# Two-layer transformer with adaptive modulation, grouped-query attention and latent attention

A Trainium2 kernel in Tile, and a series of changes to it. Each change is traced through the code, then its result is given.

The kernel runs two layers over 256 latent and 256 context tokens. In each layer it projects normalised and modulated activations, attends with grouped-query and latent heads, and adds gated output projections to the residual. Matmul operands are split into a high and a low F32R part, and `mm3` accumulates three products in a PSUM bank; ScalarE, VectorE and GpSimd evacuate, normalise and rotate, and most large tiles share the 14 slots of tag `blk`. The modulation vectors come from generators held in `self.bg`, advanced by `bg_step` and drained by `bg_flush`, so their position in the trace depends on when they are stepped. Tile derives semaphores and slot releases from that trace order, and `issue_after` adds some issue edges.

## The inputs

The reference program's inputs, by name, type and shape:

~~~text
x: float32 [1, 256, 2048]
c: float32 [1, 2048]
ctx: float32 [1, 256, 2048]
c_ctx: float32 [2048]
w_ada: float32 [2, 2048, 6144]
b_ada: float32 [2, 6144]
norm_g: float32 [2, 2048]
w_in: float32 [2, 2048, 4672]
q_gain: float32 [2, 128]
k_gain: float32 [2, 128]
cq_gain: float32 [2, 512]
ckv_gain: float32 [2, 512]
w_uq: float32 [2, 512, 1536]
w_ukv: float32 [2, 512, 2048]
w_out: float32 [2, 2048, 2048]
final_g: float32 [2048]
~~~

## The kernel

This version passes the check below. Parts that the changes do not touch are left out, as marked.

~~~python
from contextlib import ExitStack, nullcontext
from itertools import islice
import numpy as np
import concourse.bass as bass
import concourse.tile as tile
from concourse import mybir
F32 = mybir.dt.float32
F32R = mybir.dt.float32r
BF16 = mybir.dt.bfloat16
AF = mybir.ActivationFunctionType
ALU = mybir.AluOpType
AX = mybir.AxisListType
PSUM = bass.MemoryType.PSUM
DRAM = bass.MemoryType.DRAM
P = 128
D = 2048
KT = D // P
DEPTH = 2
EPS = 1e-6
LAT, CTX = (0, 1), (2, 3)
ALL = (0, 1, 2, 3)
C_KV, C_Q, C_GA, C_CQ, C_CKV, C_GM = 1024, 0, 1536, 2560, 3072, 3648
K_ID, K_SEL, K_MC, K_MS, K_N = 0, 128, 132, 260, 388
V_QG, V_KG, V_NG, V_BSH, V_BSC, V_BG, V_N = 0, 128, 256, 272, 288, 304, 320
NB_BLK, NB_RAW, NB_HI, NB_LO, NB_RAD = 14, 4, 3, 2, 2
NB_PT, NB_P, NB_TMP = 2, 3, 4
NB_ACC, NB_ATT = 4, 4
MV = 1
SH, SL = 1, 2
XQ, W0, LC, XO = 4, 1, 4, 0
OB, BB, MX = 2, 0, 0
EV, HS, PN, TW, CO = 2, 0, 0, 0, 0
BG4 = 0.0
FP = "11101110"
POOL_LO = 4
NG = 2
BG0, BG1, BG2 = 1.1, 0.9, 0.3
BGS = 4.1
BG3 = 0.5
TCKW = {"schedule_with_timeline_sim": True}
def fr(ap):
    return ap.bitcast(F32)
class Net:
    def __init__(self, ctx, tc, a):
        self.tc, self.nc, self.a = tc, tc.nc, a
        ep = lambda name, **kw: ctx.enter_context(tc.tile_pool(name=name, **kw))
# ... lines 47 to 55 left out
        self.sums, self.ada_l1 = {}, False
        self.bg_rate = 0.0
        self.bg_due = 0.0
        self.nlo = self.nw = 0
        self.start = True
        self.ra = self.order = None
        self.fast = False
    def nm(self, s):
        self.n += 1
        return f"{s}_{self.n}"
    def blk(self, s, dt=F32):
        return self.bp.tile([P, 2048], dt, tag="blk", name=self.nm(s))
    def tmp(self, s="tmp"):
        return self.tp.tile([P, 512], F32, tag="tmp", name=self.nm(s), bufs=NB_TMP)
    def sm(self, *shape):
        n = int(np.prod(shape))
        t = self.sp.tile([P, 16], F32, tag="sm", name=self.nm("sm"))[:, :n]
        if len(shape) == 2:
            t = t.rearrange("p (a b) -> p a b", a=shape[0])
        return t
    def bank(self, tag):
        bufs = {"acc": NB_ACC, "att": NB_ATT}[tag]
        return self.ps.tile([P, 512], F32, tag=tag, name=self.nm(tag), bufs=bufs)
    def raw(self, src, k, w, tag="raw"):
        t = self.wp.tile([P, 1024], F32, tag=tag, name=self.nm(tag), bufs=NB_RAW if tag == "raw" else NB_RAD)
        v = t[:, : k * w].rearrange("p (k n) -> p k n", k=k)
        after = self.ra if self.start else self.last if tag == "rad" else None
        with self.tc.issue_after(after.ins) if after else nullcontext():
            i = self.nc.sync.dma_start(out=v, in_=src.rearrange("(k p) n -> p k n", p=P))
        if tag == "raw":
            self.last = i
        return t, v
    def behind(self, on=True):
        return self.tc.issue_after(self.last.ins) if on else nullcontext()
    def wtile(self, src, k, w):
# ... lines 91 to 93 left out
        h = self.wp.tile([P, 1024], F32R, tag="hi", name=self.nm("hi"))[:, : k * w]
        lo = self.wp.tile([P, 1024], F32R, tag="lo", name=self.nm("lo"), bufs=NB_LO)[:, : k * w]
# ... lines 96 to 112 left out
    def bg_step(self):
        while self.bg:
            try:
                next(self.bg[0])
                return
            except StopIteration:
                self.bg.pop(0)
    def bg_flush(self, n=0):
        while len(self.bg) > n:
            self.bg_step()
    def mm3(self, out, lhs, rhs, first, last):
        (ah, al), (bh, bl) = lhs, rhs
        mm = self.nc.tensor.matmul
        mm(out, lhsT=ah, rhs=bh, start=first, stop=False)
        mm(out, lhsT=al, rhs=bh, start=False, stop=False)
        return mm(out, lhsT=ah, rhs=bl, start=False, stop=last)
    def split(self, hi, lo, src):
        self.nc.scalar.copy(hi, src)
        self.nc.vector.tensor_tensor(out=lo, in0=src, in1=fr(hi), op=ALU.subtract)
    def rsqrt(self, out, ss, n, d):
        shape = list(ss.shape)
        t = self.sm(*shape[1:])
        self.nc.gpsimd.tensor_scalar(out=t, in0=ss, scalar1=d / n, scalar2=EPS * d, op0=ALU.mult, op1=ALU.add)
        h = self.nhalf[:, : int(np.prod(shape[1:]))]
        if len(shape) == 3:
            h = h.rearrange("p (a b) -> p a b", a=shape[1])
        self.nc.gpsimd.tensor_tensor(out=out, in0=t, in1=h, op=ALU.pow)
    def setup(self):
        nc, a = self.nc, self.a
        cv = self.cp.tile([P, KT, 2], F32, name="cv")
        nc.sync.dma_start(out=cv, in_=a["cv"])
        self.nhalf = self.cp.tile([P, 16], F32, name="nhalf")
        nc.gpsimd.memset(self.nhalf, -0.5)
        self.scp = self.cp.tile([P, KT, 34], F32, name="scp")
        nc.gpsimd.memset(self.scp, 0.0)
        nc.scalar.activation(self.scp[:, :, 2:4], cv, AF.Silu)
    def constants(self):
        nc, a = self.nc, self.a
        k = self.cp.tile([P, K_N], F32, name="k")
# ... lines 152 to 157 left out
        for l in range(DEPTH):
            self.vec.append(self.cp.tile([P, V_N], F32, name=f"vec{l}"))
            self.mod.append([self.cp.tile([P, KT, 2], F32, name=f"mod{l}{j}") for j in range(2)])
            self.gate_d.append(self.dp.tile([2, D], F32, name=f"gate_d{l}"))
        self.y_d = [self.dp.tile([P, 4, 512], F32, name=f"y_d{c}") for c in range(2)]
        self.xres = self.dp.tile([2 * P, D], F32, name="xres")
    def ada_store(self, l, kind, f, c0):
        nc = self.nc
        k0, n = c0 // P, f.shape[1]
        wide = lambda o: self.vec[l][:, o + k0 : o + k0 + n].unsqueeze(2).broadcast_to([P, n, 2])
        out = self.mod[l][kind][:, k0 : k0 + n, :]
        nc.vector.tensor_tensor(out=out, in0=f, in1=wide(V_BSC if kind else V_BSH), op=ALU.add)
        if kind:
            nc.vector.scalar_tensor_tensor(out=out, in0=out, scalar=1.0, in1=wide(V_NG), op0=ALU.add, op1=ALU.mult)
# ... lines 172 to 175 left out
        def load(kind, m):
            r = self.blk("ra").rearrange("p (k n) -> p k n", k=n)
            wa = self.a["w_ada0"][m * P : (m + n) * P, kind * D + c0 : kind * D + c0 + w]
            self.ra = nc.sync.dma_start(out=r, in_=wa.rearrange("(k p) n -> p k n", p=P))
            return r
# ... lines 181 to 209 left out
    def cb_tile(self):
        return self.tp.tile([P, 2, 1024], F32, tag="cb", name=self.nm("cb"), bufs=1)
    def ada_half(self, half, work):
        nc = self.nc
        cb = self.cb_tile()
        hs = slice(half * 1024, half * 1024 + 1024)
        with self.behind():
            nc.sync.dma_start(out=cb, in_=self.a["cr"][:, hs].partition_broadcast(P))
        nc.scalar.activation(cb, cb, AF.Silu)
        for l, kind, vs in work:
            if (l, kind) not in self.sums:
                self.sums[l, kind] = [self.cp.tile([P, KT, len(vs)], F32, name=self.nm("as"), tag=f"as{kind}{h}") for h in range(2)]
            out = self.sums[l, kind][half]
            r0 = (0 if l == 0 else D + kind * D)
            for k in range(KT):
                r = self.raw(self.a["w_adaT"][r0 + k * P : r0 + (k + 1) * P, hs], 1, 1024, "rad")[1][:, 0, :]
                for v in vs:
                    o = out[:, k, v : v + 1]
                    for i in range(NG):
                        cs = slice(i * 1024 // NG, (i + 1) * 1024 // NG)
                        junk = self.tp.tile([P, 1024 // NG], BF16, tag="junk", name=self.nm("junk"), bufs=1)
                        nc.vector.tensor_tensor_reduce(
                            out=junk, in0=r[:, cs], in1=cb[:, v, cs], scale=1.0, scalar=o if i else 0.0, op0=ALU.mult, op1=ALU.add, accum_out=o
                        )
                yield
    def ada_done(self, l, kind):
        nc = self.nc
        s0, s1 = self.sums[l, kind]
        nv = s0.shape[2]
        nc.vector.tensor_tensor(out=s0, in0=s0, in1=s1, op=ALU.add)
        if kind < 2:
            self.ada_store(l, kind, s0, 0)
            return
        g = self.tmp("g")[:, : nv * KT].rearrange("p (v k) -> p v k", v=nv)
        b = self.vec[l][:, V_BG : V_BG + KT].unsqueeze(1).broadcast_to([P, nv, KT])
        nc.vector.tensor_tensor(out=g, in0=s0.rearrange("p k v -> p v k"), in1=b, op=ALU.add)
        ps = self.bank("att")[: nv * KT, :P]
        nc.tensor.transpose(ps, g.rearrange("p v k -> p (v k)"), self.ident)
        o = self.tmp("gr")[: nv * KT, :P]
        nc.vector.tensor_copy(o, ps)
        nc.sync.dma_start(out=self.gate_d[l].rearrange("v (k p) -> (v k) p", p=P)[: nv * KT, :], in_=o)
    def ada_rest(self):
        b, m = (0, 1), [(1, 1, (0, 1)), (1, 0, (0, 1))]
        yield from self.ada_half(0, [(0, 2, b)])
        yield from self.ada_half(1, [(0, 2, b)])
        self.ada_done(0, 2)
        with self.behind():
            self.nc.sync.dma_start(out=self.vec[1], in_=self.a["vecs"][1])
        yield from self.ada_half(1, m)
        yield from self.ada_half(0, m)
        self.ada_done(1, 1)
        self.ada_done(1, 0)
        self.ada_l1 = True
        yield from self.ada_half(0, [(1, 2, (0,))])
        yield from self.ada_half(1, [(1, 2, (0,))])
        self.ada_done(1, 2)
    def ssq(self, x, out):
        for i in range(4):
            self.ssq1(x[:, i * 512 : (i + 1) * 512], out[:, i : i + 1])
    def ssq1(self, x, out):
        self.nc.scalar.activation(self.tmp("junk"), x, AF.Square, accum_out=out)
    def xnorm(self, x, ss4):
        nc = self.nc
        ss, r = self.sm(1), self.sm(1)
        nc.vector.tensor_reduce(out=ss, in_=ss4, axis=AX.X, op=ALU.add)
        self.rsqrt(r, ss, D, 1.0)
        nc.vector.tensor_scalar(out=x, in0=x, scalar1=r, scalar2=None, op0=ALU.mult)
    def mod_part(self, l, k0, s, src, f):
        hi, lo = self.hT[k0 // 4]
        cs = slice(s * 256, s * 256 + 256)
        n = src.shape[1]
        for i in range(n):
            shift, scale = (self.mod[l][j][:, k0 + i, s : s + 1] for j in range(2))
            if l == 0 or i < MV:
                self.nc.vector.tensor_scalar(out=f[:, i, :], in0=src[:, i, :], scalar1=scale, scalar2=shift, op0=ALU.mult, op1=ALU.add)
            else:
                self.nc.scalar.activation(f[:, i, :], src[:, i, :], AF.Identity, bias=shift, scale=scale)
        j = k0 % 4
        self.split(hi[:, j : j + n, cs], lo[:, j : j + n, cs], f)
    def xT_pair(self, k0, xs):
        b = self.bank("att").rearrange("p (k t) -> p k t", k=2)
        for k in range(2):
            for t in range(2):
                self.nc.tensor.transpose(b[:, k, t * P : (t + 1) * P], xs[t][:, (k0 + k) * P : (k0 + k + 1) * P], self.ident)
        return b
    def norm_stream(self, l, s, xs):
        for k0 in range(0, KT, 2):
            b = self.xT_pair(k0, xs)
            self.mod_part(l, k0, s, b, self.tp.tile([P, 2, 256], F32, tag="p", name=self.nm("f"), bufs=NB_P))
    def h(self, kt, c):
        hi, lo = self.hT[kt // 4]
        return hi[:, kt % 4, c], lo[:, kt % 4, c]
# ... lines 302 to 344 left out
    def evac_into(self, dst, mode):
        nc = self.nc
        def f(t, ps):
            o = dst(t)
            if mode == "add":
                nc.vector.tensor_tensor(out=o, in0=ps, in1=o, op=ALU.add)
            elif t % EV:
                nc.scalar.copy(o, ps)
            else:
                nc.vector.tensor_copy(o, ps)
        return f
# ... lines 356 to 372 left out
    def tables(self, l):
        nc = self.nc
        out = []
        cs = self.tmp("cs").rearrange("p (t c) -> p t c", t=4)
        nc.sync.dma_start(out=cs, in_=self.a["rope"])
        for o in (V_QG, V_KG):
            g = self.vec[l][:, o : o + P]
            gc = self.cp.tile([P, 2, P], F32, name=self.nm("gc"), tag=f"gc{o}")
            gs = self.cp.tile([P, 2, P], F32, name=self.nm("gs"), tag=f"gs{o}")
            nc.gpsimd.tensor_tensor(out=gc, in0=cs[:, 0:2, :], in1=g.unsqueeze(1).broadcast_to([P, 2, P]), op=ALU.mult)
            for w in range(2):
                nc.gpsimd.tensor_tensor(
                    out=gs[:, :, w * 64 : w * 64 + 64],
                    in0=cs[:, 2:4, w * 64 : w * 64 + 64],
                    in1=g[:, (1 - w) * 64 : (2 - w) * 64].unsqueeze(1).broadcast_to([P, 2, 64]),
                    op=ALU.mult,
                )
            out.append((gc, gs, g))
        return out
# ... lines 392 to 403 left out
    def gain_rope(self, x, heads, t, tab):
        gc, gs, g = tab
        if t in LAT:
            self.rope(x, heads, 64, gc[:, t, :], gs[:, t, :], x)
        else:
            v = x.rearrange("p (h c) -> p h c", h=heads)
            self.nc.gpsimd.tensor_tensor(out=v, in0=v, in1=g.unsqueeze(1).broadcast_to([P, heads, P]), op=ALU.mult)
    def transposed(self, x, n, hi, lo):
        b = self.bank("att")[:, : n * P].rearrange("p (n t) -> p n t", n=n)
        for i in range(n):
            self.nc.tensor.transpose(b[:, i, :], x[:, i * P : (i + 1) * P], self.ident)
        self.split(hi, lo, b)
    def post_q(self, acc, c, t, qT):
        x = acc[:, t, :]
        self.head_ss(x, 4, self.scq[:, t, 4 * c : 4 * c + 4], P, float(P))
        self.gain_rope(x, 4, t, self.tab[0])
        ts = slice(t * P, t * P + P)
        self.transposed(x, 4, qT[0][:, :, ts], qT[1][:, :, ts])
    def post_kv(self, acc, t):
        nc = self.nc
        x = acc[:, t, 0:256]
        r = self.sm(2)
        self.head_ss(x, 2, r, P, 1.0)
        v = x.rearrange("p (h c) -> p h c", h=2)
        nc.vector.tensor_tensor(out=v, in0=v, in1=r.unsqueeze(2).broadcast_to([P, 2, P]), op=ALU.mult)
        self.gain_rope(x, 2, t, self.tab[1])
        ts = slice(t * P, t * P + P)
        self.transposed(x, 2, self.kT[:, 0, :, ts], self.kT[:, 1, :, ts])
        self.split(self.v[:, 0, t, :], self.v[:, 1, t, :], acc[:, t, 256:512])
    def lat_ss(self, x, out, d):
        ss = self.sm(1)
        self.ssq1(x, ss)
        self.rsqrt(out, ss, 512, d)
    def post_cq(self, acc, t, cqT):
        x = acc[:, t, :]
        self.lat_ss(x, self.scm[:, t : t + 1], 192.0)
        self.nc.gpsimd.tensor_tensor(out=x, in0=x, in1=self.lg, op=ALU.mult)
        ts = slice(t * P, t * P + P)
        self.transposed(x, 4, cqT[0][:, :, ts], cqT[1][:, :, ts])
    def post_ckv(self, acc, kr, t, ckvT):
        nc = self.nc
        x = acc[:, t, :]
        r = self.sm(1)
        self.lat_ss(x, r, 1.0)
        nc.vector.scalar_tensor_tensor(out=x, in0=x, scalar=r, in1=self.lg, op0=ALU.mult, op1=ALU.mult)
        ts = slice(t * P, t * P + P)
        self.transposed(x, 4, ckvT[0][:, :, ts], ckvT[1][:, :, ts])
        parts = (kr[:, t, :],)
        if t in LAT:
            parts = self.rope(kr[:, t, :], 1, 32, self.cos_m[:, t, :], self.sin_m[:, t, :], None)
        b = self.bank("att")[:, :P]
        nc.tensor.transpose(b, self.twice(parts, 0, 1), self.ident)
        kr_hi, kr_lh = self.krT[:, 0, ts], self.krT[:, 1, ts]
        nc.scalar.copy(kr_hi[0:64], b[0:64])
        nc.scalar.copy(kr_lh[64:128], b[64:128])
        nc.vector.tensor_tensor(out=kr_lh[0:64], in0=b[0:64], in1=fr(kr_hi[0:64]), op=ALU.subtract)
    def softmax(self, s, score, sc, mixed):
        nc = self.nc
        ks = slice(0, 512) if s == 0 else slice(256, 512)
        nk = ks.stop - ks.start
        l, nb = self.sm(2), self.sm(2)
        pr, banks = [], []
        for j in range(2):
            if s == 0 or j == 0:
                b = self.bank("att")
                t = self.tp.tile([P, 512], F32, tag="p", name=self.nm("p"), bufs=NB_P)
            c = slice(0, 512) if s == 0 else slice(j * nk, j * nk + nk)
            banks.append(b[:, c])
            pr.append(t[:, c])
            qs = slice((2 * s + j) * P, (2 * s + j + 1) * P)
            for i, (q, k) in enumerate(score):
                with self.after(mixed):
                    self.order = nc.tensor.matmul(banks[j], lhsT=q[:, qs], rhs=k[:, ks], start=i == 0, stop=i == len(score) - 1)
        groups = ((0,), (1,)) if s == 0 else ((0, 1),)
        for js in groups:
            c = slice(js[0], js[-1] + 1)
            v = banks[js[0]].unsqueeze(1) if s == 0 else b.rearrange("p (a k) -> p a k", a=2)
            nc.vector.tensor_reduce(out=nb[:, c], in_=v, axis=AX.X, op=ALU.max)
            nc.vector.scalar_tensor_tensor(out=nb[:, c], in0=nb[:, c], scalar=-1.0, in1=sc[:, c], op0=ALU.mult, op1=ALU.mult)
            for j in js:
                nc.scalar.activation(pr[j], banks[j], AF.Exp, bias=nb[:, j : j + 1], scale=sc[:, j : j + 1], accum_out=l[:, j : j + 1])
            nc.vector.reciprocal(l[:, c], l[:, c])
            for j in js:
                if PN == 0 or PN == 1 and j == 0:
                    nc.gpsimd.tensor_scalar(out=pr[j], in0=pr[j], scalar1=l[:, j : j + 1], scalar2=1.0, op0=ALU.mult, op1=ALU.mult)
                else:
                    nc.scalar.activation(pr[j], pr[j], AF.Copy, scale=l[:, j : j + 1])
        return pr
    def mix(self, s, pr, vh, y):
        nc = self.nc
        kts = (0, 1, 2, 3) if s == 0 else (2, 3)
        pts = []
        for i in range(0, len(kts), 2):
            b = self.bank("acc" if BB & self.where else "att").rearrange("p (k t) -> p k t", k=2)
            for k in range(2):
                for j in range(2):
                    nc.tensor.transpose(b[:, k, j * P : (j + 1) * P], pr[j][:, (i + k) * P : (i + k + 1) * P], self.ident)
            pt = [self.tp.tile([P, 2, 256], F32R, tag=f"pt{z}", name=self.nm("pt"), bufs=NB_PT) for z in range(2)]
            self.split(pt[0], pt[1], b)
            pts += [(pt[0][:, k, :], pt[1][:, k, :]) for k in range(2)]
        o = self.bank("acc" if OB & self.where else "att")[:, :256]
        for i, kt in enumerate(kts):
            self.order = self.mm3(o, vh(kt), pts[i], i == 0, i == len(kts) - 1)
        yo = y[:, s * 256 : s * 256 + 256]
        nc.vector.tensor_tensor(out=yo, in0=o, in1=yo, op=ALU.mult)
        return self.order
    def attend(self, units, fill=None, prev=None, last=True):
        step = lambda: next(fill, None) if fill else None
        mixed = None
        self.where = 2 if fill and not last else 4 if fill else 1
        for i, u in enumerate(units + [None] * last):
            cur = (u, self.softmax(*u[:3], mixed)) if u else None
            if FP[2 * i % 8] == "1":
                step()
            if prev:
                (s, _, _, vh, y), pr = prev
                m = self.mix(s, pr, vh, y)
                mixed = m if MX & (1 if not fill else 2) else None
                if FP[(2 * i + 1) % 8] == "1":
                    step()
# ... lines 524 to 526 left out
    def three(a, b):
        return [(a[0], b[0]), (a[1], b[0]), (a[0], b[1])]
    def gqa_heads(self, c, qT, g, streams):
        vh = lambda kt: (self.v[:, 0, kt, c * P : (c + 1) * P], self.v[:, 1, kt, c * P : (c + 1) * P])
        units = []
        for i in range(4):
            score = self.three([z[:, i, :] for z in qT], [self.kT[:, z, c, :] for z in range(2)])
            for s in streams:
                units.append((s, score, self.scq[:, 2 * s : 2 * s + 2, 4 * c + i], vh, g[:, i, :]))
        self.attend(units)
    def twice(self, parts, h0, n):
        x = self.tmp("tw")[:, : n * P]
        v = x.rearrange("p (h w c) -> p h w c", h=n, w=2)
        ins = [z[:, h0 * 64 : (h0 + n) * 64].rearrange("p (h c) -> p h c", h=n).unsqueeze(2).broadcast_to([P, n, 2, 64]) for z in parts]
        if len(ins) == 2:
            self.nc.gpsimd.tensor_tensor(out=v, in0=ins[0], in1=ins[1], op=ALU.add)
        else:
            (self.nc.scalar.copy if TW else self.nc.vector.tensor_copy)(v, ins[0])
        return x
# ... lines 546 to 578 left out
    def mla_pair(self, l, p, nq):
# ... lines 580 to 606 left out
        return (kn, vm, qn), steps()
    def after(self, i):
        return self.tc.issue_after(i.ins) if i else nullcontext()
    def mla_heads(self, p, kvq, g, streams, *fill):
        kn, vm, qn = kvq
        units = []
        for i in range(2):
            score = self.three([qn[:, z, i, :] for z in range(2)], [kn[:, z, i, :] for z in range(2)])
            qr = self.qrT[p // 2][:, 2 * (p % 2) + i, :]
            score += [(qr[0:64], self.krT[0:64, 0, :]), (qr, self.krT[:, 1, :])]
            vh = lambda kt, i=i: (vm[:, 0, kt, i * P : (i + 1) * P], vm[:, 1, kt, i * P : (i + 1) * P])
            for s in streams[::-1] if CO else streams:
                units.append((s, score, self.scm[:, 2 * s : 2 * s + 2], vh, g[:, 2 * (p % 2) + i, :]))
        return self.attend(units, *fill)
    def split_y(self, g):
        hi, lo = self.pairT("y")
        for i in range(4):
            self.split(hi[:, i, :], lo[:, i, :], g[:, i, :])
        return hi, lo
    def split_y2(self, ga, gb):
        hi, lo = self.pairT("y")
        r = []
        for z, g in ((0, ga), (1, gb)):
            hl = [w.rearrange("p n t -> p (n t)")[:, z * 1024 : z * 1024 + 1024].rearrange("p (n t) -> p n t", n=4) for w in (hi, lo)]
            for i in range(4):
                self.split(hl[0][:, i, :], hl[1][:, i, :], g[:, i, :])
            r.append(hl)
        return r
    def out_proj(self, *args):
        for _ in self.out_steps(*args):
            pass
    def out_steps(self, l, c, heads, ys, ts, xs, done=None, apart=False):
# ... lines 639 to 641 left out
        for s in sorted({t // 2 for t in ts}):
            gt = self.tmp("gt")
            nc.sync.dma_start(out=gt, in_=self.gate_d[l][s, c * 512 : (c + 1) * 512].partition_broadcast(P))
            gates[s] = gt
        h0s = list(range(heads[0], heads[1], 2))
        order = [(h0, t) for h0 in h0s for t in ts]
        if apart:
            order = [z for z in order if z[0] < h0s[-2]] + [(h0, t) for t in ts for h0 in h0s[-2:]]
        banks, w, last = {}, {}, None
        for h0, t in order:
            if h0 not in w:
                w[h0] = self.wtile(wo[h0 * P : (h0 + 2) * P, c * 512 : (c + 1) * 512], 2, 512)
            wh, wl = w[h0]
            if h0 == heads[0]:
                banks[t] = self.bank("acc")
            tsl = slice(t * P, t * P + P)
            with self.after(last):
                for k in range(2):
                    h = h0 + k
                    yh, yl = ys[h // 4]
                    mm = self.mm3(
                        banks[t],
                        (yh[:, h % 4, tsl], yl[:, h % 4, tsl]),
                        (wh[:, k, :], wl[:, k, :]),
                        h == heads[0],
                        h == heads[1] - 1,
                    )
            if h0 == h0s[-1]:
                last = mm if apart else None
                o = self.tmp("go")
                xc = xs[t][:, c * 512 : (c + 1) * 512]
                nc.vector.tensor_tensor(out=o, in0=banks[t], in1=gates[t // 2], op=ALU.mult)
                e = nc.vector if l == 1 and c == 3 else nc.gpsimd
                e.tensor_tensor(out=xc, in0=xc, in1=o, op=ALU.add)
                if done:
                    done(t, c, xc)
            if t == ts[-1]:
                yield
    def layer_common(self, l):
        nc = self.nc
        self.tab = self.tables(l)
        self.scq = self.cp.tile([P, 4, 8], F32, name=self.nm("scq"), tag="scq")
        self.scm = self.cp.tile([P, 4], F32, name=self.nm("scm"), tag="scm")
    def lat_gain(self, l, i):
        self.lg = self.tmp("lg")
        self.nc.sync.dma_start(out=self.lg, in_=self.a["lat_gain"][l][:, i, :])
    v4t = staticmethod(lambda z: z.rearrange("p (t c) -> p t c", t=4))
    def new_kv(self):
        kT = self.blk("kT", F32R)
        self.kT = kT.rearrange("p (z h t) -> p z h t", z=2, h=2)
        vv = self.blk("v", F32R)
        self.v = vv.rearrange("p (z t c) -> p z t c", z=2, t=4)
    def pairT(self, s, n=512, dt=F32R):
        if n == 256:
            v = self.blk(s, dt).rearrange("p (z n t) -> p z n t", z=2, n=4)
            return [v[:, 0], v[:, 1]]
        return [self.blk(s, F32R).rearrange("p (n t) -> p n t", n=4) for _ in range(2)]
    def new_krT(self):
        self.krT = self.cp.tile([P, 2, 512], F32R, name=self.nm("krT"), tag="krT")
    def layer0(self):
# ... lines 702 to 704 left out
        def stream(s):
            for t in (2 * s, 2 * s + 1):
                xs[t] = self.blk("x")
                nc.sync.dma_start(out=xs[t], in_=(a["ctx"] if s else a["x"])[(t % 2) * P : (t % 2 + 1) * P, :])
        def normed(s):
            for t in (2 * s, 2 * s + 1):
                ss4 = self.sm(4)
                self.ssq(xs[t], ss4)
                self.xnorm(xs[t], ss4)
        def transposed(s, kts, after=None):
            for k0 in kts[::2]:
                with self.after(after):
                    b = self.xT_pair(k0, (xs[2 * s], xs[2 * s + 1]))
                o = fs[k0 // 4][:, k0 % 4 : k0 % 4 + 2, s * 256 : s * 256 + 256]
                (nc.scalar.copy if k0 % 4 else nc.vector.tensor_copy)(o, b)
        edges = (0, 1, 2, 4, 6, 8, 12, 16)
        parts = [range(*e) for e in zip(edges, edges[1:])]
        bgs = [[self.ada_pe(l, P * p[0], P * len(p), len(p) <= 1)] for p in parts]
        self.hT = [None] * 4
        if XO == 0:
            stream(0)
            self.constants()
            stream(1)
        elif XO == 2:
            self.constants()
        next(bgs[0][0])
        if XO == 1:
            stream(0)
            self.constants()
            stream(1)
        nc.sync.dma_start(out=self.vec[0], in_=a["vecs"][0])
        if XO == 2:
            stream(0)
            stream(1)
        fs = [self.v4t(self.blk("xT")) for _ in range(4)]
        e = 4 * XQ
        for s in (0, 1):
            normed(s)
            transposed(s, range(e))
        self.bg += bgs[0]
        self.bg_flush()
        def modulated(p):
            for k0 in p[::2]:
                if k0 % 4 == 0:
                    self.hT[k0 // 4] = self.pairT("h")
                for s in (0, 1):
                    f = fs[k0 // 4][:, k0 % 4 : k0 % 4 + min(2, len(p)), s * 256 : s * 256 + 256]
                    self.mod_part(l, k0, s, f, f)
        modulated(parts[0])
        for s in (0, 1):
            transposed(s, range(e, KT), self.burst)
        acc = {}
        kr = self.cp.tile([P, 4, 64], F32, name="kr0", tag="kr")
        def run(name, kts, mode, post=None):
            if name not in acc:
                acc[name] = self.v4t(self.cb_tile().rearrange("p v k -> p (v k)") if name == "q0" else self.blk(name))
            dst = acc[name]
            whole = lambda t: dst[:, t, :]
            if name == "ckv":
                self.proj_tok(l, C_CKV, 288, kts, ALL, self.evac_into(lambda t: dst[:, t, 0:288], mode))
                e1 = self.evac_into(lambda t: dst[:, t, 288:512], mode)
                e2 = self.evac_into(lambda t: kr[:, t, :], mode)
                def ev(t, ps):
                    e1(t, ps[:, :224])
                    e2(t, ps[:, 224:288])
                    if post:
                        post(t)
                self.proj_tok(l, C_CKV + 288, 288, kts, ALL, ev)
            elif name == "g0":
                self.proj_feat(l, C_GA, 512, kts, dst, mode, KT - 1 in kts)
            else:
                c0 = {"kv": C_KV, "q0": C_Q, "q1": C_Q + 512, "cq": C_CQ}[name]
                e = self.evac_into(whole, mode)
                def ev(t, ps):
                    e(t, ps)
                    if post:
                        post(t)
                self.proj_tok(l, c0, 512, kts, ALL, ev)
        for p, nxt, bg in zip(parts, parts[1:], bgs[1:]):
            self.bg += bg
            if len(nxt) <= 1 and W0:
                for g in bg:
                    next(g)
            if p[0] == LC:
                self.layer_common(l)
            self.bg_rate = BGS
            todo = True
            for j in ("kv", "q0", "q1", "g0"):
                run(j, p, "add" if p[0] else "copy")
                if todo and not self.bg:
                    modulated(nxt)
                    todo = False
            if todo:
                self.bg_flush()
                modulated(nxt)
        self.start = False
# ... lines 801 to 806 left out
        def gate(i):
            if i == 0:
                run("g0", rest, "add")
                gs[0] = acc["g0"]
                return
            gs[i] = self.v4t(self.blk("g"))
            c0 = C_GA + 512 * i if i < 2 else C_GM + 512 * (i - 2)
            self.proj_feat(l, c0, 512, range(KT), gs[i], "copy", True)
# ... lines 815 to 831 left out
        gate(3)
        self.bg_rate = BG1
        self.qrT = self.pairT("qr")
        self.mla_qr(l, ALL)
        self.order = prev = None
        nxt, fill = self.mla_pair(l, 0, 512)
        for p in range(4):
# ... lines 839 to 843 left out
            else:
                for c in range(2):
                    gs[c] = self.v4t(self.blk("y"))
                    nc.sync.dma_start(out=gs[c], in_=self.y_d[c])
                ys = [self.split_y(gs[i]) for i in range(3)]
                xn = [None] * 4
                ss4 = {t: self.sm(4) for t in ALL}
                def done(t, c, xc):
                    if t in LAT:
                        nc.sync.dma_start(out=self.xres[t * P : (t + 1) * P, c * 512 : (c + 1) * 512], in_=xc)
                    self.ssq1(xc, ss4[t][:, c : c + 1])
                self.bg_rate = BG3
                first = self.out_steps(l, 0, (0, 16), ys, (2, 3, 0, 1), xn, done)
                fill = islice(first, 6)
            prev = self.mla_heads(p, cur, gs[2 + p // 2], (0, 1), fill, prev, p == 3)
        self.order = None
        ys.append(self.split_y(gs[3]))
        for t in (2, 3, 0, 1):
            src = a["x"] if t in LAT else a["ctx"]
            xn[t] = self.blk("xn")
            nc.sync.dma_start(out=xn[t], in_=src[(t % 2) * P : (t % 2 + 1) * P, :])
        for _ in fill:
            pass
        for _ in first:
            pass
        for c in (1, 2):
            self.out_proj(l, c, (0, 16), ys, (2, 3, 0, 1), xn, done)
        while not self.ada_l1:
            self.bg_step()
        self.bg_rate = BG4
        self.hT = [self.pairT("h") for _ in range(4)]
        for s, ts in ((1, CTX), (0, LAT)):
            self.out_proj(l, 3, (0, 16), ys, ts, xn, done)
            for t in ts:
                self.xnorm(xn[t], ss4[t])
            self.norm_stream(1, s, [xn[t] for t in ts])
    def layer1(self):
        nc, a = self.nc, self.a
        l = 1
        self.bg_rate = BG4
        self.layer_common(l)
        kr = self.cp.tile([P, 4, 64], F32, name="kr1", tag="kr")
        kv, ckv = self.v4t(self.blk("kv")), self.v4t(self.blk("ckv"))
        self.new_kv()
        self.ckvT = self.pairT("ckvT")
        self.new_krT()
        full = range(KT)
        self.lat_gain(l, 1)
        for ts in (CTX, LAT):
            e = self.evac_into(lambda t: kv[:, t, :], "copy")
            def ev_kv(t, ps):
                e(t, ps)
                self.post_kv(kv, t)
            self.proj_tok(l, C_KV, 512, full, ts, ev_kv)
            self.proj_tok(l, C_CKV, 288, full, ts, self.evac_into(lambda t: ckv[:, t, 0:288], "copy"))
            e1 = self.evac_into(lambda t: ckv[:, t, 288:512], "copy")
            e2 = self.evac_into(lambda t: kr[:, t, :], "copy")
            def ev(t, ps):
                e1(t, ps[:, :224])
                e2(t, ps[:, 224:288])
                self.post_ckv(ckv, kr, t, self.ckvT)
            self.proj_tok(l, C_CKV + 288, 288, full, ts, ev)
        gs = [None] * 4
        self.bg_rate = BG2
        def gate(i):
            if i % 2 == 0:
                gs[i], gs[i + 1] = self.pairT("g", 256, F32)
            c0 = C_GA + 512 * i if i < 2 else C_GM + 512 * (i - 2)
            self.proj_feat(l, c0, 256, full, gs[i], "copy", True)
# ... lines 913 to 916 left out
            def ev_q(t, ps):
                e(t, ps)
                self.post_q(q, c, t, qT)
# ... lines 920 to 926 left out
        def ev_cq(t, ps):
            e3(t, ps)
            self.post_cq(cq, t, self.cqT)
# ... lines 930 to 935 left out
        for t in LAT:
            xn.append(self.blk("xn"))
            nc.sync.dma_start(out=xn[t], in_=self.xres[t * P : (t + 1) * P, :])
        ys = [None] * 4
        self.order = None
        nxt, fill = self.mla_pair(l, 0, 256)
        for p in range(4):
            for _ in fill:
                pass
            cur = nxt
            if p < 3:
                nxt, fill = self.mla_pair(l, p + 1, 256)
                self.order = None
                for _ in fill:
                    pass
            self.mla_heads(p, cur, gs[2 + p // 2], (0,), fill)
            if p == 0:
                self.bg_flush()
                ys[0], ys[1] = self.split_y2(gs[0], gs[1])
            self.out_proj(l, p, (0, 8), ys, LAT, xn)
        ys[2], ys[3] = self.split_y2(gs[2], gs[3])
        ss4 = {t: self.sm(4) for t in LAT}
        fg = self.blk("fg")
        nc.sync.dma_start(out=fg, in_=a["fg"])
        xg = [self.blk("xg") for t in LAT]
        def done(t, c, xc):
            self.ssq1(xc, ss4[t][:, c : c + 1])
            cs = slice(c * 512, c * 512 + 512)
            if c < 3:
                nc.gpsimd.tensor_tensor(out=xg[t][:, cs], in0=xc, in1=fg[:, cs], op=ALU.mult)
        for c in range(4):
            self.out_proj(l, c, (8, 16), ys, LAT, xn, done, c == 3)
        for t in LAT:
            ss, r = self.sm(1), self.sm(1)
            nc.vector.tensor_reduce(out=ss, in_=ss4[t], axis=AX.X, op=ALU.add)
            self.rsqrt(r, ss, D, 1.0)
            o, m = xg[t], 768
            nc.scalar.activation(o[:, :m], o[:, :m], AF.Copy, scale=r)
            nc.vector.scalar_tensor_tensor(out=o[:, 1536:], in0=xn[t][:, 1536:], scalar=r, in1=fg[:, 1536:], op0=ALU.mult, op1=ALU.mult)
            nc.vector.tensor_scalar(out=o[:, m:1536], in0=o[:, m:1536], scalar1=r, scalar2=None, op0=ALU.mult)
            for cs in (slice(0, m), slice(m, D)):
                nc.sync.dma_start(out=a["out"][t * P : (t + 1) * P, cs], in_=o[:, cs])
def build(tc, a):
    with ExitStack() as ctx:
        net = Net(ctx, tc, a)
        net.setup()
        net.layer0()
        net.layer1()
def _rope(n, dim):
    rows = n // 64
    row = np.repeat(np.arange(rows, dtype=np.float32), 64)
    col = np.tile(np.arange(64, dtype=np.float32), rows)
    nf = dim // 4
    inv = (np.float64(10000.0) ** (-np.arange(nf, dtype=np.float64) / nf)).astype(np.float32)
    ang = np.concatenate([row[:, None] * inv[None], col[:, None] * inv[None]], axis=-1).astype(np.float64)
    c, s = np.cos(ang).astype(np.float32), np.sin(ang).astype(np.float32)
    return np.concatenate([c, c], axis=1), np.concatenate([-s, s], axis=1)
def _consts():
    k = np.zeros((P, K_N), np.float32)
    k[:, K_ID : K_ID + P] = np.eye(P)
    for g in range(4):
        for v in range(4):
            k[32 * g + v, K_SEL + v] = 1.0
    tok = lambda z: z.reshape(2, P, -1).transpose(1, 0, 2).reshape(P, -1)
    c, s = _rope(256, 64)
    k[:, K_MC : K_MC + 128] = tok(c)
    k[:, K_MS : K_MS + 128] = tok(s)
    c, s = _rope(256, 128)
    return k, np.concatenate([tok(c), tok(s)], axis=1).reshape(P, 4, P)
def layout(x, c, ctx, c_ctx, w_ada, b_ada, norm_g, w_in, q_gain, k_gain, cq_gain, ckv_gain, w_uq, w_ukv, w_out, final_g):
    A = lambda z: np.asarray(z)
    fm = lambda z: A(z).reshape(DEPTH, KT, P).transpose(0, 2, 1)
    rep = lambda z: np.broadcast_to(A(z)[:, None, :], (DEPTH, P, A(z).shape[-1]))
    b = A(b_ada).reshape(DEPTH, 3, D)
    uq = A(w_uq).reshape(DEPTH, 512, 8, 192)
    ukv = A(w_ukv).reshape(DEPTH, 512, 8, 256)
    consts, rope = _consts()
    r = {
        "rope": rope,
        "x": A(x)[0],
        "ctx": A(ctx)[0],
        "cv": np.stack([A(c)[0].reshape(KT, P), A(c_ctx).reshape(KT, P)], axis=-1).transpose(1, 0, 2),
        "consts": consts,
        "vecs": np.concatenate([rep(q_gain), rep(k_gain), fm(norm_g), fm(b[:, 0]), fm(b[:, 1]), fm(b[:, 2])], axis=-1),
        "cr": np.stack([A(c)[0], A(c_ctx)], axis=0),
        "lat_gain": np.stack([rep(cq_gain), rep(ckv_gain)], axis=2),
        "w_ada0": A(w_ada)[0, :, : 2 * D],
        "w_adaT": np.concatenate([A(w_ada)[0, :, 2 * D :].T, A(w_ada)[1].T], axis=0),
        "w_in": A(w_in),
        "w_uq": np.concatenate([uq[..., :128].reshape(DEPTH, 512, 1024), uq[..., 128:].reshape(DEPTH, 512, 512)], axis=-1),
        "w_ukv": np.concatenate([ukv[..., :128].reshape(DEPTH, 512, 1024), ukv[..., 128:].reshape(DEPTH, 512, 1024)], axis=-1),
        "w_out": A(w_out),
        "fg": np.broadcast_to(A(final_g)[None, :], (P, D)),
    }
    return {k: np.ascontiguousarray(v) for k, v in r.items()}
def declare(nc, arrays):
    a = {k: nc.dram_tensor(f"in_{k}", v.shape, mybir.dt.from_np(v.dtype), kind="ExternalInput").ap() for k, v in arrays.items()}
    a["out"] = nc.dram_tensor("out_0", (256, D), F32, kind="ExternalOutput").ap()
    return a
def kernel(**inputs):
    import concourse.bacc as bacc
    from concourse.bass_utils import run_bass_kernel_spmd
    arrays = layout(**inputs)
    nc = bacc.Bacc("TRN2", target_bir_lowering=False, num_devices=1)
    a = declare(nc, arrays)
    with tile.TileContext(nc, **TCKW) as tc:
        build(tc, a)
    r = run_bass_kernel_spmd(nc, [{f"in_{k}": v for k, v in arrays.items()}], core_ids=[0])
    return r.results[0]["out_0"].reshape(1, 256, D)
~~~

## The check

Each version is built for the chip and then run in the instruction-level simulator with its race detector on. The run must end, and the outputs must be finite and agree with the reference within bounds. A version can fail by a data race (a PSUM bank conflict among them), a semaphore race, a deadlock, NaN or inf, wrong values, a read of memory that it has not written, or a refusal by the build. The simulator fills memory that was never written with NaN and refuses most reads of bytes that still belong to an earlier tile. Tile gives a tile its slot at its first write; tiles of one tag take their slots in the order in which the code first writes them, while other ready work may be reordered; a deadlock over slots is found when the kernel is built.

## Change 1, to the kernel above

~~~diff
--- before.py
+++ after.py
@@ -751,8 +751,7 @@
                     f = fs[k0 // 4][:, k0 % 4 : k0 % 4 + min(2, len(p)), s * 256 : s * 256 + 256]
                     self.mod_part(l, k0, s, f, f)
         modulated(parts[0])
-        for s in (0, 1):
-            transposed(s, range(e, KT), self.burst)
+        self.layer_common(l)
         acc = {}
         kr = self.cp.tile([P, 4, 64], F32, name="kr0", tag="kr")
         def run(name, kts, mode, post=None):
~~~

The change replaces the second loop of `transposed` calls in `layer0` with a call of `layer_common(l)`, which still runs again when `p[0] == LC`. Two things are to be checked: whether `range(e, KT)` is empty, so that every column of `fs` is still written, and whether the second call's `gc`, `gs`, `scq` and `scm` tiles can get slots after the first call's.

`XQ` is 4, so `e = 4 * XQ` is 16, and `KT = D // P` is 16. The removed loop passes `range(16, 16)`, and `for k0 in kts[::2]` makes no trip over it. The earlier `transposed(s, range(e))` makes eight trips for each `s`, with `k0` = 0, 2, … 14, and each writes two columns of `fs[k0 // 4]` for 256 tokens. All 16 columns and 512 tokens are written before `modulated(parts[0])`.

The added call runs `tables(0)`, which reads `cs`, loaded in the same function, and `self.vec[0]`, whose load is traced earlier. GpSimd writes tiles of tags `gc0`, `gs0`, `gc128` and `gs128`. Until `p[0] == LC`, `run` gets no `post`, so `post_q`, `post_kv` and `post_cq` are not entered from it.

The second call takes new tiles under the same tags. A release depends on a tile's accessors, and those of the first tiles are traced before it, so even one slot per tag passes on without a circle. The first `scq` and `scm`, unwritten there, take no slot. Later readers use the second call's tiles, which hold the same tables.

Verdict: it passes the check.

Result: the version passed the check.

## Change 2, to the kernel above

~~~diff
--- before.py
+++ after.py
@@ -27,7 +27,7 @@
 NB_ACC, NB_ATT = 4, 4
 MV = 1
 SH, SL = 1, 2
-XQ, W0, LC, XO = 4, 1, 4, 0
+XQ, W0, LC, XO = 1, 0, 4, 2
 OB, BB, MX = 2, 0, 0
 EV, HS, PN, TW, CO = 2, 0, 0, 0, 0
 BG4 = 0.0
@@ -253,8 +253,6 @@
         yield from self.ada_half(0, [(0, 2, b)])
         yield from self.ada_half(1, [(0, 2, b)])
         self.ada_done(0, 2)
-        with self.behind():
-            self.nc.sync.dma_start(out=self.vec[1], in_=self.a["vecs"][1])
         yield from self.ada_half(1, m)
         yield from self.ada_half(0, m)
         self.ada_done(1, 1)
@@ -679,6 +677,8 @@
                 yield
     def layer_common(self, l):
         nc = self.nc
+        if l == 1:
+            nc.sync.dma_start(out=self.vec[1], in_=self.a["vecs"][1])
         self.tab = self.tables(l)
         self.scq = self.cp.tile([P, 4, 8], F32, name=self.nm("scq"), tag="scq")
         self.scm = self.cp.tile([P, 4], F32, name=self.nm("scm"), tag="scm")
@@ -950,7 +950,6 @@
                     pass
             self.mla_heads(p, cur, gs[2 + p // 2], (0,), fill)
             if p == 0:
-                self.bg_flush()
                 ys[0], ys[1] = self.split_y2(gs[0], gs[1])
             self.out_proj(l, p, (0, 8), ys, LAT, xn)
         ys[2], ys[3] = self.split_y2(gs[2], gs[3])
~~~

The change sets new values for `XQ`, `W0` and `XO`, moves the load of `self.vec[1]` from `ada_rest` to `layer_common` for layer 1, and drops `self.bg_flush()` from `layer1`. Two things are to be checked: whether `self.vec[1]` is written before `ada_store` reads it for layer 1, and whether `gate_d[1]` is written before `out_steps` reads it for layer 1.

`ada_rest` calls `self.ada_done(1, 1)` and `self.ada_done(1, 0)`, and sets `self.ada_l1 = True` only after both. Each enters `ada_store(1, ...)`, where VectorE reads `self.vec[1]`: first columns 288 to 303 through `wide(V_BSC)`, then `V_NG`, then `V_BSH`. In `layer0`, `while not self.ada_l1: self.bg_step()` forces these reads into the trace before `norm_stream(1, ...)`.

The moved load stands in `layer_common` under `if l == 1`, and `build` calls `net.layer1()` after `net.layer0()`. The reads are therefore traced before the write. Tile finds no earlier writer to wait on, and instead orders the DMA behind the reads. VectorE reads a `vec1` tile that nothing has filled.

`gate_d[1]` is a second risk: without `self.bg_flush()`, that line no longer forces `ada_done(1, 2)` ahead of `out_steps`. It would be met later, because `gt` shares tag `tmp` with the earlier `junk` tiles of `post_ckv`, whose data descend from `hT`, and so from `mod[1]`. The read in `ada_store` breaks first.

Verdict: it reads memory that it has not written, or goes out of bounds.

Result: the version read memory that it had not written, or went out of bounds.

~~~text
RuntimeError: Attempt to read data for sbuf tensor vec1_88 (id: 13) accessed memory that's uninitialized
~~~

## Change 3, to the kernel above

~~~diff
--- before.py
+++ after.py
@@ -27,7 +27,7 @@
 NB_ACC, NB_ATT = 4, 4
 MV = 1
 SH, SL = 1, 2
-XQ, W0, LC, XO = 4, 1, 4, 0
+XQ, W0, LC, XO = 1, 0, 4, 2
 OB, BB, MX = 2, 0, 0
 EV, HS, PN, TW, CO = 2, 0, 0, 0, 0
 BG4 = 0.0
~~~

The change sets `XQ, W0, LC, XO` to 1, 0, 4, 2, which moves `constants()` and the `stream` loads, defers most trips of the loop in `transposed` past `modulated(parts[0])`, and stops the early `next(g)`. Two things are to be checked: whether the `blk` slots suffice in the new order of first writes, and whether `self.burst` names an already traced instruction when the deferred `transposed` calls use it.

`NB_BLK` is 14. In `load` a 2048-wide tile holds `n` times `w` columns; for `parts[0]` `w` is 128, so each of two kinds fills one `ra` tile. Four `x` tiles and `fs[0]` follow, since `e` is 4: seven slots. `self.bg_flush()` ends that generator, `hT[0]` takes two, and the deferred calls fill `fs[1]` to `fs[3]`: ten. After the last `xT_pair` the `x` tiles are done, leaving six. The first loop trip adds `kv`, `q1`, `g0` and two `ra` tiles: eleven. Later trips write the same `blk` tiles as before the change. `W0` matters only there, where `len(nxt) <= 1`; `modulated(nxt)` still runs only with `self.bg` empty or flushed, so `mod` is written first.

`self.burst` is evaluated as an argument at the call, so its value is bound before any deferred transpose is traced; the version it starts from evaluates it there too, with an empty range. `self.after` gives `nullcontext()` for None, and otherwise an edge from the new transposes back to an existing instruction, which closes no circle here, since that instruction waits for no slot that the transposes release. `constants()` still precedes the load of `self.vec[0]`. `modulated(parts[0])` reads only `fs[0]`, and the deferred calls fill the rest before the loop. Slots and order hold.

Verdict: it passes the check.

Result: the version passed the check.
